# A change to a kernel

A Trainium2 kernel in raw Bass. Each change is traced through the code before it is run; then its result is given, and at the end why.

## The inputs

From the reference program:

~~~python
D_MODEL = 1024
BATCH = 1
SEQ = 256
DEPTH = 1
CHUNK = 64
EXPAND = 2
E_A = EXPAND * D_MODEL // 2
E_B = EXPAND * D_MODEL // 2
A_GROUPS = 8
A_BLOCK = 128
B_GROUPS = 8
CONV_WIDTH = 31
PLE_DIM = 256
NORM_EPS = 1e-6
LN_EPS = 1e-5
N_IN = 3 * E_A + 3 * E_B + 2 * D_MODEL
SPLIT_IDX = [E_A, 2 * E_A, 3 * E_A, 3 * E_A + E_B, 3 * E_A + 2 * E_B,
             3 * E_A + 3 * E_B, 3 * E_A + 3 * E_B + D_MODEL]
HEAD_DIM = 64
N_HEADS_A = 8
N_HEADS_B = 8
D_A = N_HEADS_A * HEAD_DIM
D_B = N_HEADS_B * HEAD_DIM
N_IDX_HEADS = 8
IDX_DIM = 64
D_RNN = 512
N_RNN_BLOCKS = 8
RNN_BLOCK = D_RNN // N_RNN_BLOCKS
CONV_WIDTH_2 = 4
LRU_C = 8.0
D_FF = 4 * D_MODEL
MOBA_BLOCK = 256
MOBA_TOPK = 3
DSA_MAX_TOPK = 256
Q_BLOCK = 128
N_BUCKETS = 32
MAX_DISTANCE = 128
N_BRANCHES = 3
N_ATTN_HEADS = N_HEADS_A + N_HEADS_B
EPS = 1e-6
NEG = -1e30
D_IN = sum(IN_SPLITS)
IN_OFFSETS = tuple(int(o) for o in np.cumsum(IN_SPLITS)[:-1])
_drawn_inputs = setup_inputs
def setup_inputs(seed=0):
    out = dict(first_inputs(seed))
    for name, value in second_inputs(seed + 1).items():
        if name != "x":
            out[name + "_2"] = value
    return out
def setup_inputs(seed=0):
    import zlib
    import numpy as np
    out = dict(_drawn_inputs(seed))
    spreads = {}
    factors = {'b_in': 3.315,
     'a_ln_g': 3.936,
     'a_ln_b': 6.404,
     'b_conv_b': 4.24,
     'b_gn_g': 3.392,
     'b_gn_b': 6.577,
     'ple_norm_g': 9.977,
     'b_r_2': 8.0,
     'b_i_2': 7.289,
     'a_bs': 2.895}
    for name, (base, spread) in spreads.items():
        noise = np.random.default_rng([zlib.crc32(name.encode()), seed]).standard_normal(out[name].shape)
        drawn = base * np.exp(spread * noise) if base else spread * noise
        out[name] = __import__('jax').numpy.asarray(drawn.astype(out[name].dtype))
    for name, factor in factors.items():
        out[name] = (out[name] * factor).astype(out[name].dtype)
    return out
~~~

## The kernel

This version passes the check below. Parts that the changes do not touch are left out, as marked.

~~~python
import numpy as np
import concourse.bass as bass
from concourse import mybir
from contextlib import ExitStack
F32 = mybir.dt.float32
F32R = mybir.dt.float32r
ALU = mybir.AluOpType
ACT = mybir.ActivationFunctionType
P = 128
S = 256
D = 1024
KD = D // P
NR = S // P
# ... lines 14 to 16 left out
DH = 64
HEADS = 8
# ... lines 19 to 22 left out
COPIES = P // (2 * HEADS)
# ... lines 24 to 27 left out
IDX_SCALE = (HEADS ** -0.5) * (DH ** -0.5)
# ... lines 29 to 33 left out
def plan_units():
# ... lines 35 to 37 left out
    for kind, n in (("v", 4), ("u", 4), ("za", 4), ("zb", 4), ("ga", 4), ("gb", 4), ("pa", 4), ("pb", 4),
                    ("ple", 1), ("out", 4), ("ple2", 1), ("gate", 4), ("qi", 2), ("ki", 1), ("xc", 2),
                    ("yc", 2), ("kb", 2), ("qb", 2), ("vb", 2), ("qa", 2), ("ka", 2), ("va", 2),
                    ("g2", 12), ("pc2", 2), ("pb2", 2), ("pa2", 2), ("wo", 4), ("up", 1)):
# ... lines 42 to 46 left out
FIRST = {}
for _c, (_kind, _j) in enumerate(UNITS):
    if _j == 0:
        FIRST[_kind] = _c
ACT_DRAINS = ("ab", "ag", "v", "u", "za", "zb", "ga", "gb", "up")
DVE_DRAINS = ("pa", "pb", "out", "gate", "qi", "ki", "xc", "yc", "kb", "qb", "vb", "qa", "ka", "va", "g2",
              "pc2", "pb2", "pa2", "wo")
# ... lines 54 to 57 left out
IDX_AT = 54
# ... lines 59 to 62 left out
PAIRS = HEADS
# ... lines 64 to 79 left out
def block_program(nc, I, onehot, causal, scratch, out):
    ctx = ExitStack()
    with ctx:
# ... lines 83 to 155 left out
        ident = sb("ident", [P, P])
        ones = sb("ones", [P, P])
        ones_r = ones[:, :].bitcast(F32R)
        o128 = sb("o128", [P, P])
# ... lines 160 to 166 left out
        r_bc = sb("r_bc", [P, S])
        r8_bc = sb("r8_bc", [P, S])
        r2_bc = sb("r2_bc", [P, S])
        r3_bc = sb("r3_bc", [P, S])
        r_col = sb("r_col", [P, NR])
        wi = sb("wi", [P, NR, HEADS])
        top8 = sb("top8", [P, NR, HEADS])
# ... lines 174 to 182 left out
        wiT = r3_bc[DH:DH + HEADS, :]
# ... lines 184 to 189 left out
        sums = ctx.enter_context(nc.psum_tensor("sums", [P, 4, 512], F32))
        U = [sums[:, i, :] for i in range(SLOTS)]
        M = [ctx.enter_context(nc.psum_tensor(f"misc{i}", [P, 512], F32)) for i in range(4)] + [sums[:, 3, :]]
        names = """loaded0 loaded1 loaded2 wiT_ready wi_T wi_ready x_loaded0 x_loaded1 vec_loaded vec2_loaded early_loaded
# ... lines 194 to 198 left out
            ya_lo yb_hi yb_lo mg_hi mg_lo x1_hi x1_lo sq_ready ms_ready r1_std gate_sig x2_ready
            b2_hi b2_lo sq12 ms2_ready s2_std s3_pre s3_std rb_ready rcol_T rcol_ready gfree dots
# ... lines 201 to 210 left out
        Sm = sems
# ... lines 212 to 215 left out
        def ring_view(ring, c):
            kind = UNITS[c][0]
            if kind == "ki":
                return ring[:, c % SLOTS, :].rearrange("p (k n) -> p k n", k=KD)[:, :, 0:DH + HEADS]
            return ring[:, c % SLOTS, 0:unit_words(c)]
        off1 = {"u": 0, "v": 1024, "za": 2048, "ab": 3072, "ag": 4096, "zb": 5120, "ga": 6144, "gb": 7168}
        off2 = {"qa": 0, "ka": 512, "va": 1024, "qb": 1536, "kb": 2048, "vb": 2560, "qi": 3072, "ki": 3584,
                "wi": 3648, "xc": 3656, "yc": 4168, "g2": 4680}
        w1 = I["w_in"][0].rearrange("(k p) n -> p k n", p=P)
        w2 = I["w_in_2"][0].rearrange("(k p) n -> p k n", p=P)
        def unit_source(c):
# ... lines 227 to 234 left out
            if kind in ("pa2", "pb2", "pc2"):
# ... lines 236 to 244 left out
        def load_bias(eng, pair):
            head0 = HEADS + 2 * pair if pair < 4 else 2 * (pair - 4)
# ... lines 247 to 256 left out
        def _(sy):
# ... lines 258 to 260 left out
            def load(c):
# ... lines 262 to 266 left out
                k = {"ple": 2, "ple2": 2, "pa2": 4, "pb2": 4, "pc2": 4}.get(kind, KD)
                if kind == "ki":
                    dst = slot3(raw, c % SLOTS, KD)
                    sy.dma_start(dst[:, :, 0:DH + HEADS], w2[:, :, off2["ki"]:off2["ki"] + DH + HEADS]
# ... lines 271 to 277 left out
            for c in range(LOOP0):
# ... lines 279 to 298 left out
                if c == FIRST["wo"]:
                    sy.wait_ge(Sm["pv_mm"], 2 * HEADS)
# ... lines 301 to 331 left out
        def _(gp):
            for t, val in ((ident, 0.0), (ones, 1.0), (o128, 1.0 / P), (o1024, 1.0 / D)):
# ... lines 334 to 336 left out
            gp.affine_select(out=ident[:, :], in_=ident[:, :], compare_op=ALU.not_equal, fill=1.0, base=0,
# ... lines 338 to 349 left out
            for c in range(FIRST["gate"] + 1):
# ... lines 351 to 377 left out
                elif kind == "za":
# ... lines 379 to 394 left out
            for h in range(HEADS):
# ... lines 396 to 410 left out
        def _(act):
# ... lines 412 to 418 left out
            act.activation(table_probe[:, :], ones[0:1, 0:1], ACT.Sqrt)
# ... lines 420 to 452 left out
            def take_tmp():
# ... lines 454 to 457 left out
                elif n >= 11:
# ... lines 459 to 471 left out
            for c in range(1, FIRST["pa"] + 1):
# ... lines 473 to 479 left out
                elif kind == "ag":
                    drain_tiles(c - 1, tmp_tile(take_tmp()), ACT.Sigmoid, col)
                elif kind == "v":
# ... lines 483 to 488 left out
                elif kind == "u":
                    drain_tiles(c - 1, lambda n, j=j: u_act[:, 2 * j + n, :], ACT.Gelu_apprx_tanh, col)
                elif kind == "za":
                    drain_tiles(c - 1, tmp_tile(take_tmp()), ACT.Silu, col)
                elif kind == "zb":
                    drain_tiles(c - 1, lambda n, j=j: z_b[:, 2 * j + n, :], ACT.Silu, col)
                elif kind == "ga":
                    act.wait_ge(Sm["ya_lo"], j + 1)
                    drain_tiles(c - 1, lambda n, j=j: gate_a[:, 2 * j + n, :], ACT.Sigmoid, col)
                elif kind == "gb":
# ... lines 499 to 551 left out
            act.activation(r3_bc[:, :], M[4][:, 0:S], ACT.Sqrt, bias=EPS).then_inc(Sm["r1_std"], 1)
# ... lines 553 to 556 left out
            for j in range(4):
# ... lines 558 to 561 left out
                act.wait_ge(Sm["x2_ready"], j + 1)
# ... lines 563 to 571 left out
            act.activation(r3_bc[:, :], r8_bc[:, :], ACT.Sqrt).then_inc(Sm["s3_std"], 1)
            act.activation(r2_bc[:, :], M[4][:, 0:S], ACT.Sqrt, bias=EPS).then_inc(Sm["s2_std"], 1)
            def relus(h):
                act.wait_ge(Sm["dots"], h + 1)
# ... lines 576 to 581 left out
                    act.activation(z[h % 2][:, cols], z[h % 2][:, cols], ACT.Exp, bias=nmx[:, h, r:r + 1],
                                   accum_out=rs[:, h, r:r + 1]).then_inc(Sm["exp_done"], 1)
            def copy_pT(h):
                act.wait_ge(Sm["t_mm"], h + 1)
                if h >= 2:
                    act.wait_ge(Sm["pv_mm"], h - 1)
                act.activation(pT[h % 2], M[2 + h % 2][:, 0:384], ACT.Copy).then_inc(Sm["pT_copied"], 1)
            def round_o(t):
                act.wait_ge(Sm["pv_mm"], 2 * (t + 1))
                act.activation(a_hi[:, t, :], M[4][:, S * (t % 2):S * (t % 2) + S], ACT.Copy
                               ).then_inc(Sm["o_hi"], 1)
            for c in range(FIRST["qi"] + 1, FIRST["pc2"] + 1):
                kind, j = UNITS[c - 1]
                hi(c + 2)
                if kind == "yc":
                    act.wait_ge(Sm["dve_drained"], drained_count(c - 1))
                    act.activation(yc[:, 2 * j:2 * j + 2, :], tmp[:, j, :].rearrange("p (t s) -> p t s", t=2),
                                   ACT.Gelu_apprx_tanh).then_inc(Sm["yc_act"], 1)
                if IDX_AT < c <= IDX_AT + 4:
                    for h in (2 * (c - IDX_AT - 1), 2 * (c - IDX_AT - 1) + 1):
                        relus(h)
                if c == LRU_AT + 1:
                    for t in range(NT):
                        act.wait_ge(Sm["ri_ready"], t + 1)
                        act.activation(lru_r[:, t, :], M[t][:, 0:S], ACT.Sigmoid, bias=vec2[:, D_BR + t:D_BR + t + 1])
                        act.activation(lru_i[:, t, :], M[t][:, S:2 * S], ACT.Sigmoid,
                                       bias=vec2[:, D_BI + t:D_BI + t + 1]).then_inc(Sm["ri_act"], 1)
                if c == LRU_AT + 2:
                    for t in range(NT):
                        col = sp[:, 7, t:t + 1]
                        if t == 0:
                            act.wait_ge(Sm["ri_act"], NT)
                            act.wait_ge(Sm["lam_ready"], 1)
                        act.activation(lru_a[:, t, :], lru_r[:, t, :], ACT.Exp, scale=col)
                        act.activation(lru_b[:, t, :], lru_r[:, t, :], ACT.Tanh, scale=col
                                       ).then_inc(Sm["lru_act"], 1)
                if c == LRU_AT + 3:
                    act.wait_ge(Sm["lru_dve"], 1)
                    act.activation(lru_b, lru_b, ACT.Sqrt, scale=-1.0).then_inc(Sm["lru_act"], 1)
                if c == LRU_AT + 5:
                    act.wait_ge(Sm["lru_dve"], 4)
                    act.activation(c_hi[:, :, :], lru_a, ACT.Copy).then_inc(Sm["yc_hi"], 1)
                if kind == "g2":
                    act.wait_ge(Sm["dve_drained"], drained_count(c - 1))
                    if j == 0:
                        act.wait_ge(Sm["yc_lo"], 1)
                    act.activation(gates2[:, 2 * j:2 * j + 2, :],
                                   tmp[:, j % 3, :].rearrange("p (t s) -> p t s", t=2), ACT.Tanh, scale=0.5
                                   ).then_inc(Sm["g_act"], 1)
                t, odd = divmod(c - HEAD_AT, 2)
                if not odd:
                    if 1 <= t <= PAIRS:
                        copy_pT(2 * t - 2)
                        copy_pT(2 * t - 1)
# ... lines 636 to 646 stand in the diff
                        act.wait_ge(Sm["mg_added"], 4 + n + 1)
                        act.activation(b_hi[:, 2 * n:2 * n + 2, :], merged[:, 2 * n:2 * n + 2, :], ACT.Copy,
                                       scale=0.5).then_inc(Sm["m2_hi"], 1)
                    hi(FIRST["pc2"] + 3 + j)
            for j in range(4):
                c = FIRST["wo"] + j
                act.wait_ge(Sm["dve_drained"], drained_count(c))
                for k in (2 * j, 2 * j + 1):
                    act.activation(a_hi[:, k, :], xT[:, k, :], ACT.Copy, scale=vec2[:, D_MLP + k:D_MLP + k + 1]
                                   ).then_inc(Sm["x4_hi"], 1)
                hi(c + 3)
            for b in range(4):
                act.wait_ge(Sm["x4T"], b + 1)
                act.activation(x4_rows[:, :, S * b:S * b + S].rearrange("p r (k s) -> p k r s", k=2),
                               M[b][:, :].rearrange("p (k r s) -> p k r s", k=2, r=NR), ACT.Copy
                               ).then_inc(Sm["x4_copied"], 1)
            act.wait_ge(Sm["x4_copied"], 4)
            for r in range(NR):
                act.activation(y_sq, x4_rows[:, r, :], ACT.Square, accum_out=ssq[:, r:r + 1]
                               ).then_inc(Sm["r4_ssq"], 1)
                act.wait_ge(Sm["r4_ssq"], r + 1)
            act.wait_ge(Sm["multiplied"], UP0 + 1)
            act.activation(tmp[:, 0, :], U[UP0 % SLOTS][:, :], ACT.Relu).then_inc(Sm["act_drained"], 1)
            act.wait_ge(Sm["sq_up"], 1)
            act.activation(b_hi[:, 0:2, :], tmp[:, 1, :].rearrange("p (t s) -> p t s", t=2), ACT.Copy
                           ).then_inc(Sm["h_hi"], 1)
            def hi_at(slot, count_loaded, count_mult):
                act.wait_ge(loaded[slot], count_loaded)
                act.wait_ge(Sm["multiplied"], count_mult)
                act.activation(whi[:, slot, :], raw[:, slot, :], ACT.Copy).then_inc(Sm["hi_ready"], 1)
            def loop_body(i, last=False):
                for q in range(PAIRS_A_TURN):
                    for half in range(2):
                        c = LOOP0 + 2 * q + half
                        n = c + 2
                        if not (last and n > LOOP0 + 6):
                            hi_at(n % SLOTS, 32 * i + 16 * (n // SLOTS + 1), 6 * i + (n - SLOTS + 1))
                        if half == 1:
                            act.wait_ge(Sm["multiplied"], 6 * i + c)
                            act.wait_ge(Sm["h_lo"], 3 * i + q + 1)
                            act.activation(tmp[:, 0, :].rearrange("p (t s) -> p t s", t=2), sums[:, 2:4, S:2 * S],
                                           ACT.Copy).then_inc(Sm["act_drained"], 1)
                            act.wait_ge(Sm["sq_up"], 3 * i + q + 2)
                            b = 2 * ((q + 1) % 3)
                            act.activation(b_hi[:, b:b + 2, :], tmp[:, 1, :].rearrange("p (t s) -> p t s", t=2),
                                           ACT.Copy).then_inc(Sm["h_hi"], 1)
            with act.Fori(0, LOOP_PAIRS // PAIRS_A_TURN - 1) as i:
                loop_body(i)
            loop_body(LOOP_PAIRS // PAIRS_A_TURN - 1, last=True)
            act.activation(table_probe[:, :], ones[0:1, 0:1], ACT.Sqrt)
            for r in range(NR):
                for half in range(2):
                    n = 2 * r + half
# ... lines 700 to 709 left out
        def _(ve):
# ... lines 711 to 870 left out
                ve.tensor_tensor(dst, two(U[c % SLOTS][:, :]), by, ALU.mult).then_inc(Sm["dve_drained"], 1)
# ... lines 872 to 903 left out
            ve.tensor_copy(heads_sb.rearrange("b (h a) -> b h a", a=COPIES),
                           relb_sb.rearrange("b (h a) -> b h a", a=1).to_broadcast([32, 2 * HEADS, COPIES])
# ... lines 906 to 925 left out
            for j in range(4):
# ... lines 927 to 932 left out
                ve.tensor_tensor(tiles, tiles, two(U[c % SLOTS][:, :]), ALU.add).then_inc(Sm["dve_drained"], 1)
# ... lines 934 to 944 left out
                elif j == 1:
                    log_terms(9, 7, 5)
                elif j == 2:
# ... lines 948 to 951 left out
            link(ve.reciprocal(r_bc[:, :], r3_bc[:, :]))
# ... lines 953 to 958 left out
            for j in range(4):
                c = FIRST["gate"] + j
                bc = r_bc[:, :].rearrange("p (a s) -> p a s", a=1).to_broadcast([P, 2, S])
                ve.wait_ge(Sm["multiplied"], c + 1)
                if j == 3:
                    ve.wait_ge(Sm["x2_ready"], 1)
# ... lines 965 to 972 left out
                ve.tensor_tensor(tiles, tiles, two(tmp[:, j % 3, :]), ALU.add).then_inc(Sm["x2_ready"], 1)
# ... lines 974 to 979 left out
            ve.reciprocal(r_bc[:, :], r3_bc[:, :]).then_inc(Sm["rb_ready"], 1)
            ve.wait_ge(Sm["rb_ready"], 1)
            link(ve.tensor_scalar(r8_bc[:, :], r_bc[:, :], DH ** -0.5, None, ALU.mult))
            bc = r_bc[:, :].rearrange("p (a s) -> p a s", a=1).to_broadcast([P, 2, S])
            bc8 = r8_bc[:, :].rearrange("p (a s) -> p a s", a=1).to_broadcast([P, 2, S])
            def score_step(h):
                ve.wait_ge(Sm["relu_done"], h + 1)
                for r, cols in ((1, slice(0, S)), (0, slice(S, S + P))):
                    if h == 0:
                        ve.wait_ge(Sm["wi_ready"], NR)
                        ve.tensor_scalar(score[:, cols], relu_t[0][:, cols], wi[:, r, 0:1], None, ALU.mult
                                         ).then_inc(Sm["sc_step"], 1)
                    else:
                        ve.wait_ge(Sm["sc_step"], 2 * h - (r == 1))
                        ve.scalar_tensor_tensor(score[:, cols], relu_t[h % 2][:, cols], wi[:, r, h:h + 1],
                                                score[:, cols], ALU.mult, ALU.add).then_inc(Sm["sc_step"], 1)
            topk = [0]
            def top_rounds(n):
                for _ in range(n):
                    i = topk[0]
                    topk[0] += 1
                    views = ((1, score[:, 0:S]), (0, score[:, S:S + P]))
                    for r, v in views:
                        ve.wait_ge(Sm["km_step"], 4 * i - (r == 1)) if i else ve.wait_ge(Sm["sc_step"], 18)
                        ve.max(top8[:, r, :], v).then_inc(Sm["km_step"], 1)
                    for r, v in views:
                        ve.wait_ge(Sm["km_step"], 4 * i + 2 - (r == 1))
                        ve.match_replace(v, top8[:, r, :], v, TAKEN).then_inc(Sm["km_step"], 1)
            def logits(h):
                ve.wait_ge(Sm["s_mm"], h + 1)
                pair = h // 2
                if h < HEADS:
                    ve.wait_ge(Sm["bkm_ready"], 2 * (h + 1))
                    b1, b0 = bkm[h % 2][:, 0:S], bkm[h % 2][:, S:S + P]
                else:
                    wait_bias(ve, pair)
                    bt = bias_t[:, pair % 2, h % 2, :]
                    b1, b0 = bt, bt[:, P:S]
                if h >= 2:
                    ve.wait_ge(Sm["t_mm"], h - 1)
                for r, cols, b in ((1, slice(0, S), b1), (0, slice(S, S + P), b0)):
                    ve.tensor_tensor_reduce(out=z[h % 2][:, cols], in0=M[h % 2][:, cols], in1=b, scale=1.0,
                                            scalar=-3.4e38, op0=ALU.add, op1=ALU.max, accum_out=mx[:, h, r:r + 1]
                                            ).then_inc(Sm["mx_ready"], 1)
                ve.wait_ge(Sm["mx_ready"], 2 * (h + 1))
                ve.tensor_scalar(nmx[:, h, :], mx[:, h, :], -1.0, None, ALU.mult).then_inc(Sm["z_ready"], 1)
            def normalise(h):
                ve.wait_ge(Sm["exp_done"], 2 * (h + 1))
                link(ve.reciprocal(rr[:, h, :], rs[:, h, :]))
                for r, cols in ((1, slice(0, S)), (0, slice(S, S + P))):
                    ve.tensor_scalar(z[h % 2][:, cols], z[h % 2][:, cols], rr[:, h, r:r + 1], None, ALU.mult
                                     ).then_inc(Sm["p_ready"], 1)
            def lo_o(t):
                ve.wait_ge(Sm["o_hi"], t + 1)
                split_lo(a_lo[:, t, :], M[4][:, S * (t % 2):S * (t % 2) + S], a_hi[:, t, :], "o_lo")
            for c in range(FIRST["qi"] + 1, FIRST["pc2"] + 1):
                kind, j = UNITS[c - 1]
                lo(c + 2)
                d = c - 1
                if kind == "qi":
                    drain(d, qi[:, 2 * j:2 * j + 2, :], bc)
                elif kind == "ki":
                    ve.wait_ge(Sm["multiplied"], d + 1)
                    for half in range(2):
                        ve.tensor_tensor(ki[DH * half:DH * half + DH, :], U[d % SLOTS][0:DH, 0:S], r_bc[0:DH, :],
                                         ALU.mult)
                    ve.tensor_copy(wiT, U[d % SLOTS][DH:DH + HEADS, 0:S]).then_inc(Sm["dve_drained"], 1)
                elif kind == "xc":
                    if j == 0:
                        ve.memset(xc[:, :, 0:TAPS2 - 1], 0.0).then_inc(Sm["xcc_ready"], 1)
# ... lines 1050 to 1059 stand in the diff
                    drain(d, two(tmp[:, j, :]), bc)
                elif kind in ("kb", "ka", "qb", "qa"):
                    dst = {"kb": kb, "ka": ka, "qb": qb, "qa": qa}[kind]
                    if kind == "qa" and j == 0:
                        ve.wait_ge(Sm["ri_ready"], NT)
                        ve.wait_ge(Sm["km_ready"], 1)
                    drain(d, dst[:, 2 * j:2 * j + 2, :], bc8 if kind[0] == "q" else bc)
                elif kind in ("vb", "va"):
                    dst = vb if kind == "vb" else va
                    ve.wait_ge(Sm["multiplied"], d + 1)
                    for r in range(NR):
                        ins = ve.tensor_scalar(dst[:, r, S * j:S * j + S], U[d % SLOTS][:, S * r:S * r + S],
                                               r_col[:, r:r + 1], None, ALU.mult)
                    ins.then_inc(Sm["dve_drained"], 1)
                elif kind == "g2":
                    if j >= 3:
                        ve.wait_ge(Sm["g_act"], j - 2)
                    elif j == 0:
                        ve.wait_ge(Sm["yc_act"], 2)
                    drain(d, two(tmp[:, j % 3, :]), bc)
                if c == X3_AT:
                    ve.wait_ge(Sm["s2_std"], 1)
                    link(ve.reciprocal(r2_bc[:, :], r2_bc[:, :]))
                if X3_AT < c <= X3_AT + KD:
                    k = c - X3_AT - 1
                    ve.scalar_tensor_tensor(xT[:, k, :], xT[:, k, :], col(vec, C_FIN + k), r2_bc[:, :],
                                            ALU.mult, ALU.mult).then_inc(Sm["x3_ready"], 1)
                if IDX_AT < c <= IDX_AT + 4:
                    for h in (2 * (c - IDX_AT - 1), 2 * (c - IDX_AT - 1) + 1):
                        score_step(h)
                if c == IDX_AT + 4:
                    for r, cols in ((1, slice(0, S)), (0, slice(S, S + P))):
                        ve.wait_ge(Sm["sc_step"], 16)
                        ve.wait_ge(Sm["late_loaded"], 16 * 7)
                        ve.scalar_tensor_tensor(score[:, cols], score[:, cols], IDX_SCALE, causal_sb[:, cols],
                                                ALU.mult, ALU.add).then_inc(Sm["sc_step"], 1)
                if kind == "xc" and j == 1:
                    ve.wait_ge(Sm["xcc_ready"], 1)
                    ve.wait_ge(Sm["dve_drained"], drained_count(d))
                    for k in range(TAPS2):
                        for t in range(NT):
                            if k == 0:
                                ve.tensor_scalar(xcc[:, t, :], xc[:, t, 0:S], col(vec2, D_CW2 + t),
                                                 col(vec2, D_CB2 + t), ALU.mult, ALU.add
                                                 ).then_inc(Sm["xcc_ready"], 1)
                            else:
                                ve.wait_ge(Sm["xcc_ready"], NT * (k - 1) + t + 2)
                                ve.scalar_tensor_tensor(xcc[:, t, :], xc[:, t, k:k + S],
                                                        col(vec2, D_CW2 + NT * k + t), xcc[:, t, :], ALU.mult,
                                                        ALU.add).then_inc(Sm["xcc_ready"], 1)
                if TOP_AT <= c < TOP_AT + 4:
                    top_rounds(KEEP // 8 // 4)
                if c == TOP_AT + 4:
                    ve.wait_ge(Sm["km_step"], 4 * (KEEP // 8))
                    ve.tensor_scalar(keep, score, -2e38, NEG, ALU.is_gt, ALU.mult).then_inc(Sm["km_ready"], 2)
                if c == LRU_AT + 2:
                    ve.wait_ge(Sm["lru_act"], NT)
                    ve.wait_ge(Sm["ri_act"], NT)
                    link(ve.tensor_tensor(lru_r, lru_a, lru_a, ALU.mult))
                    ve.scalar_tensor_tensor(lru_b, lru_r, 1.0, lru_b, ALU.add, ALU.mult
                                            ).then_inc(Sm["lru_dve"], 1)
                    ve.tensor_tensor(lru_i, lru_i, xcc, ALU.mult).then_inc(Sm["lru_dve"], 1)
                if c == LRU_AT + 4:
                    ve.wait_ge(Sm["lru_act"], NT + 1)
                    link(ve.tensor_tensor(lru_i, lru_i, lru_b, ALU.mult))
                    for t in range(NT):
                        ins = ve.tensor_tensor_scan(lru_r[:, t, :], lru_a[:, t, :], lru_i[:, t, :], 0.0,
                                                    ALU.mult, ALU.add)
                    ins.then_inc(Sm["lru_dve"], 1)
                    ve.wait_ge(Sm["lru_dve"], 3)
                    ve.wait_ge(Sm["yc_act"], 2)
                    ve.tensor_tensor(lru_a, lru_r, yc, ALU.mult).then_inc(Sm["lru_dve"], 1)
                if c == LRU_AT + 5:
                    ve.wait_ge(Sm["yc_hi"], 1)
                    split_lo(c_lo[:, :, :], lru_a, c_hi[:, :, :], "yc_lo")
                t, odd = divmod(c - HEAD_AT, 2)
                if not odd:
                    if 0 <= t < PAIRS:
                        logits(2 * t)
                        logits(2 * t + 1)
                elif t >= 0:
# ... lines 1141 to 1148 stand in the diff
                c = FIRST["pc2"] + n
                g0 = KD * {"pc2": 2, "pb2": 1, "pa2": 0}[kind]
                ve.wait_ge(Sm["multiplied"], c + 1)
                for half in range(2):
                    t = 4 * j + 2 * half
                    src = U[c % SLOTS] if half == 0 else M[c % SLOTS]
                    tiles = merged[:, t:t + 2, :]
                    by = gates2[:, g0 + t:g0 + t + 2, :]
                    dst = tiles if kind == "pc2" else two(tmp[:, half, :])
                    ins = ve.scalar_tensor_tensor(dst, by, 1.0, two(src[:, :]), ALU.add, ALU.mult)
                    if half == 0:
                        chain[0] += 1
                        ins.then_inc(Sm["vchain"], 1)
                    else:
                        ins.then_inc(Sm["dve_drained"], 1)
                if kind != "pc2":
                    for half in range(2):
                        t = 4 * j + 2 * half
                        tiles = merged[:, t:t + 2, :]
                        if half == 0:
                            ve.wait_ge(Sm["vchain"], chain[0])
                        else:
                            ve.wait_ge(Sm["dve_drained"], drained_count(c))
                        ins = ve.tensor_tensor(tiles, tiles, two(tmp[:, half, :]), ALU.add)
                        if kind == "pb2":
                            link(ins)
                        else:
                            ins.then_inc(Sm["mg_added"], 1)
                    if kind == "pa2":
                        for half in range(2):
                            t = 4 * j + 2 * half
                            ve.wait_ge(Sm["m2_hi"], 2 * j + half + 1)
                            ve.scalar_tensor_tensor(b_lo[:, t:t + 2, :], merged[:, t:t + 2, :], 0.5,
                                                    b_hi[:, t:t + 2, :].bitcast(F32), ALU.mult, ALU.subtract
                                                    ).then_inc(Sm["m2_lo"], 1)
                else:
# ... lines 1185 to 1190 stand in the diff
                tiles = xT[:, 2 * j:2 * j + 2, :]
                if j == 0:
                    ve.wait_ge(Sm["x3_ready"], KD)
                ve.tensor_tensor(tiles, tiles, two(U[c % SLOTS][:, :]), ALU.add).then_inc(Sm["dve_drained"], 1)
                for k in (2 * j, 2 * j + 1):
                    ve.wait_ge(Sm["x4_hi"], k + 1)
                    ve.scalar_tensor_tensor(a_lo[:, k, :], xT[:, k, :], col(vec2, D_MLP + k),
                                            a_hi[:, k, :].bitcast(F32), ALU.mult, ALU.subtract
                                            ).then_inc(Sm["x4_lo"], 1)
                if j < 2:
                    lo(c + 3)
            lo(UP0 + 1)
            lo(UP0 + 2)
            ve.wait_ge(Sm["r4_ssq"], NR)
            link(ve.tensor_scalar(rinv[:, :], ssq[:, :], 1.0 / D, EPS, ALU.mult, ALU.add))
            ve.reciprocal(rr[:, 0, :], rinv[:, :]).then_inc(Sm["r4_ready"], 1)
            act0 = drained_count(UP0)
            def square_lo(count, slot):
                ve.wait_ge(Sm["h_hi"], count)
                split_lo(b_lo[:, 2 * slot:2 * slot + 2, :], two(tmp[:, 1, :]), b_hi[:, 2 * slot:2 * slot + 2, :],
                         "h_lo")
            ve.wait_ge(Sm["act_drained"], act0)
            ve.tensor_tensor(tmp[:, 1, :], tmp[:, 0, :], tmp[:, 0, :], ALU.mult).then_inc(Sm["sq_up"], 1)
            square_lo(1, 0)
            def relu_squares(drained, summed, count, slot):
                ve.wait_ge(Sm["act_drained"], drained)
                ve.tensor_tensor(two(tmp[:, 0, :]), sums[:, 2:4, 0:S], two(tmp[:, 0, :]), ALU.add
                                 ).then_inc(Sm["up_summed"], 1)
                ve.wait_ge(Sm["up_summed"], summed)
                ve.scalar_tensor_tensor(tmp[:, 1, :], tmp[:, 0, :], 0.0, tmp[:, 0, :], ALU.max, ALU.mult
                                        ).then_inc(Sm["sq_up"], 1)
                square_lo(count, slot)
            def loop_body(i, last=False):
                for q in range(PAIRS_A_TURN):
                    for half in range(2):
                        c = LOOP0 + 2 * q + half
                        if half == 1:
                            relu_squares(3 * i + (act0 + q + 1), 3 * i + (q + 1), 3 * i + (q + 2), (q + 1) % 3)
                        n = c + 2
                        if not (last and n > LOOP0 + 6):
                            ve.wait_ge(Sm["hi_ready"], 6 * i + (n + 1))
                            ve.tensor_tensor(wlo[:, n % SLOTS, :], raw[:, n % SLOTS, :],
                                             whi[:, n % SLOTS, :].bitcast(F32), ALU.subtract
                                             ).then_inc(Sm["lo_ready"], 1)
            with ve.Fori(0, LOOP_PAIRS // PAIRS_A_TURN - 1) as i:
                loop_body(i)
            loop_body(LOOP_PAIRS // PAIRS_A_TURN - 1, last=True)
            ve.wait_ge(Sm["r4_ready"], 1)
            ve.wait_ge(Sm["x4_copied"], 4)
            ve.wait_ge(Sm["late_loaded"], 16 * 8)
            for r in range(NR):
                for half in range(2):
                    n, cols = 2 * r + half, slice(512 * half, 512 * half + 512)
# ... lines 1244 to 1258 left out
        def _(pe):
            def rows_T(src, k, r, dst):
                return pe.transpose(dst, src[:, r, P * k:P * k + P], ident[:, :])
# ... lines 1262 to 1344 left out
            def conv_mean(b):
# ... lines 1346 to 1350 left out
                for t in range(NT):
                    ins = pe.matmul(M[t // 2][:, S * (t % 2):S * (t % 2) + S], o128[:, :], conv[:, 4 * b + t, :],
# ... lines 1353 to 1368 left out
            for c in range(FIRST["pa"]):
# ... lines 1370 to 1374 left out
                elif c == 0:
# ... lines 1376 to 1378 left out
                if c == 8:
                    pe.wait_ge(Sm["wsT_sb"], 1)
                    for h in range(2):
                        pe.matmul(M[2 + h][:, :], ones[:, :], wsT[:, 4 * h:4 * h + 4, :], start=True, stop=True
# ... lines 1383 to 1437 left out
            def mean_squares():
                pe.wait_ge(Sm["r1_std"], 1)
                pe.wait_ge(Sm["x2_ready"], 1)
                for dst, sq, summed in ((M[4], sq1, "sq1_summed"), (M[0], sq2, "sq2_summed")):
                    pe.wait_ge(Sm[summed], 3)
                    for k in range(2):
                        ins = pe.matmul(dst[:, 0:S], o1024[:, :], sq[:, k, :], start=k == 0, stop=k == 1)
                ins.then_inc(Sm["ms2_ready"], 1)
            arriving([FIRST["qi"], FIRST["qi"] + 1], b_hi, b_lo, arrival("b2_hi", "b2_lo"), between=mean_squares)
            halves = [slice(0, DH), slice(DH, 2 * DH)]
            def dots(pair):
                if pair >= 2:
                    pe.wait_ge(Sm["relu_done"], 2 * (pair - 1))
                banks = [M[(2 * pair) % 4], M[(2 * pair + 1) % 4]]
                for bank, q in zip(banks, halves):
                    pe.matmul(bank[:, 0:S], qi[q, pair, P:S], ki[q, :], start=True, stop=True)
                for bank, q in zip(banks, halves):
                    pe.matmul(bank[:, S:S + P], qi[q, pair, 0:P], ki[q, 0:P], start=True, stop=True
                              ).then_inc(Sm["dots"], 1)
            def scores(t):
                q_, k_ = (qb, kb) if t < PAIRS // 2 else (qa, ka)
                ht = t % (PAIRS // 2)
                if t in (0, PAIRS // 2):
                    pe.wait_ge(Sm["dve_drained"], drained_count(FIRST["vb" if t == 0 else "va"] + 1))
                if t >= 1:
                    pe.wait_ge(Sm["z_ready"], 2 * t)
                else:
                    pe.wait_ge(Sm["ri_act"], NT)
                for n, q in enumerate(halves):
                    pe.matmul(M[n][:, 0:S], q_[q, ht, P:S], k_[q, ht, :], start=True, stop=True)
                for n, q in enumerate(halves):
                    pe.matmul(M[n][:, S:S + P], q_[q, ht, 0:P], k_[q, ht, 0:P], start=True, stop=True
                              ).then_inc(Sm["s_mm"], 1)
            def probs_T(t):
                if t >= 1:
                    pe.wait_ge(Sm["pT_copied"], 2 * t)
                for n in range(2):
                    pe.wait_ge(Sm["p_ready"], 2 * (2 * t + n + 1))
                    for m, at in enumerate((S, 0, P)):
                        ins = pe.transpose(M[2 + n][:, P * m:P * m + P], z[n][:, at:at + P], ident[:, :])
                    ins.then_inc(Sm["t_mm"], 1)
            def values(t):
                v, head = (vb, 2 * t) if t < PAIRS // 2 else (va, 2 * t - HEADS)
                cols = [slice(DH * (head + n), DH * (head + n) + DH) for n in range(2)]
                pe.wait_ge(Sm["pT_copied"], 2 * (t + 1))
                if t >= 1:
                    pe.wait_ge(Sm["o_lo"], t)
                a = S * (t % 2)
                for n, q in enumerate(halves):
                    pe.matmul(M[4][q, a:a + S], v[:, 0, cols[n]], pT[n][:, 0:S], start=True, stop=False)
                for n, q in enumerate(halves):
                    pe.matmul(M[4][q, a + P:a + S], v[:, 1, cols[n]], pT[n][:, S:S + P], start=False, stop=True
                              ).then_inc(Sm["pv_mm"], 1)
# ... lines 1491 to 1502 stand in the diff
                    rows_out(c, b_hi, b_lo)
                elif kind == "ki":
                    begin(c)
                    product(U[c % SLOTS][0:DH + HEADS, 0:S], weights(c % SLOTS, KD, 0, DH + HEADS), tiles(b_hi, b_lo), KD
                            ).then_inc(Sm["multiplied"], 1)
                else:
# ... lines 1509 to 1531 stand in the diff
                    pe.wait_ge(Sm["late_loaded"], 16 * 7)
                    for t in range(NT):
                        for w in range(2):
                            ins = pe.matmul(M[t][:, S * w:S * w + S], w_gates[:, w, t, :], xcc[:, t, :], start=True,
                                            stop=True)
                        ins.then_inc(Sm["ri_ready"], 1)
                attention(c)
            def branch(c, h, l, t0):
                begin(c)
                if c >= FIRST["pc2"] + SLOTS:
                    pe.wait_ge(Sm["dve_drained"], drained_count(c - SLOTS))
                for n in range(4):
                    bank = (U if n < 2 else M)[c % SLOTS]
                    ins = product(bank[:, S * (n % 2):S * (n % 2) + S], weights(c % SLOTS, 4, P * n, P * n + P),
                                  tiles(h, l, t0), 4)
# ... lines 1547 to 1554 stand in the diff
            pe.wait_ge(Sm["o_lo"], 8)
            branch(FIRST["pa2"], a_hi, a_lo, 4)
            branch(FIRST["pa2"] + 1, a_hi, a_lo, 4)
            arriving([FIRST["wo"], FIRST["wo"] + 1], b_hi, b_lo, arrival("m2_hi", "m2_lo", 2), early=4)
            for j in range(2, 4):
                columns(FIRST["wo"] + j, b_hi, b_lo)
            def residual_T():
                pe.wait_ge(Sm["dve_drained"], drained_count(FIRST["wo"] + 3))
                for k in range(KD):
                    for r in range(NR):
                        at = S * (k % 2) + P * r
                        ins = pe.transpose(M[k // 2][:, at:at + P], xT[:, k, P * r:P * r + P], ident[:, :])
                    if k % 2:
                        ins.then_inc(Sm["x4T"], 1)
            def up_block(slot):
                for n in range(2):
                    bank, wt = sums[:, 2 + n, :], weights(slot, KD, P * n, P * n + P)
                    for k in range(KD):
                        wh, wl = wt(k)
                        pe.matmul(bank.rearrange("p (b s) -> p b s", b=2), wh, a_parts[:, :, k, :], start=k == 0,
                                  stop=False, skip_group_check=True)
                        ins = pe.matmul(bank[:, 0:S], wl, a_hi[:, k, :], start=False, stop=k == KD - 1,
                                        skip_group_check=True)
                ins.then_inc(Sm["multiplied"], 1)
            def down_block(slot, h0, first, last):
                wh = whi[:, slot, :].rearrange("p (k n) -> p k n", k=2)
                wl = wlo[:, slot, :].rearrange("p (k n) -> p k n", k=2)
                for r in range(NR):
                    rows = slice(P * r, P * r + P)
                    for half in range(2):
                        cols = slice(512 * half, 512 * half + 512)
                        dst = M[2 * r + half][:, :]
                        for k in range(2):
                            hh, hl = b_hi[:, h0 + k, rows], b_lo[:, h0 + k, rows]
                            pe.matmul(dst, hh, wh[:, k, cols], start=first and k == 0, stop=False,
                                      skip_group_check=True)
                            pe.matmul(dst, hl, wh[:, k, cols], start=False, stop=False, skip_group_check=True)
                            ins = pe.matmul(dst, hh, wl[:, k, cols], start=False, stop=last and k == 1,
                                            skip_group_check=True)
                        if last:
                            ins.then_inc(Sm["y_mm"], 1)
                if not last:
                    ins.then_inc(Sm["multiplied"], 1)
            arriving([UP0], a_hi, a_lo, arrival("x4_hi", "x4_lo"), between=residual_T)
            def pairs(i, first=False):
                for q in range(PAIRS_A_TURN):
                    c = LOOP0 + 2 * q
                    pe.wait_ge(Sm["lo_ready"], 6 * i + lo_count(c))
                    if not (first and q == 0):
                        pe.wait_ge(Sm["up_summed"], 3 * i + q)
                    up_block(c % SLOTS)
                    if first and q == 0:
                        pe.wait_ge(Sm["x4_copied"], 4)
                    pe.wait_ge(Sm["lo_ready"], 6 * i + lo_count(c + 1))
# ... lines 1609 to 1630 left out
    row, key = np.arange(P)[:, None], np.arange(S)[None, :]
    one = np.where(key <= P + row, 0.0, NEG)
# ... lines 1633 to 1652 left out
~~~

## The check

Each version is built for the chip and then run in the instruction-level simulator with its race detector on. The run must end, and the outputs must be finite and agree with the reference within bounds. A version can fail by a data race, a semaphore race, a deadlock, NaN or inf, wrong values, a read of memory that it has not written, or a refusal by the build. The simulator fills memory that was never written with NaN and refuses most reads of bytes that still belong to an earlier tile.

## Change 1, to the kernel above

~~~diff
--- before.py
+++ after.py
@@ -636,11 +636,13 @@
                     if 0 <= t < PAIRS:
                         exps(2 * t)
                         exps(2 * t + 1)
-                elif 1 <= t <= PAIRS:
-                    round_o(t - 1)
+                elif 2 <= t <= PAIRS:
+                    round_o(t - 2)
             for j in range(6):
                 if j < 4:
                     hi(FIRST["pc2"] + 3 + j)
+                if j == 1:
+                    round_o(PAIRS - 1)
                 if j >= 4:
                     for half in range(2):
                         n = 2 * (j - 4) + half
@@ -1050,10 +1052,10 @@
                     else:
                         ve.wait_ge(Sm["rcol_T"], 1)
                         ve.wait_ge(Sm["wi_T"], 1)
-                        ve.tensor_copy(r_col[:, :], M[3][:, 0:NR]).then_inc(Sm["rcol_ready"], 1)
+                        ve.tensor_copy(r_col[:, :], M[4][:, 0:NR]).then_inc(Sm["rcol_ready"], 1)
                         ve.wait_ge(Sm["rcol_ready"], 1)
                         for r in range(NR):
-                            ve.tensor_scalar(wi[:, r, :], M[2][:, HEADS * r:HEADS * (r + 1)], r_col[:, r:r + 1],
+                            ve.tensor_scalar(wi[:, r, :], M[4][:, HEADS * (r + 1):HEADS * (r + 2)], r_col[:, r:r + 1],
                                              None, ALU.mult).then_inc(Sm["wi_ready"], 1)
                     drain(d, xc[:, 2 * j:2 * j + 2, TAPS2 - 1:TAPS2 - 1 + S], bc)
                 elif kind == "yc":
@@ -1141,8 +1143,8 @@
                     if t < PAIRS:
                         normalise(2 * t)
                         normalise(2 * t + 1)
-                    if 1 <= t <= PAIRS:
-                        lo_o(t - 1)
+                    if 2 <= t <= PAIRS:
+                        lo_o(t - 2)
             ve.wait_ge(Sm["g_act"], 12)
             for n in range(6):
                 kind, j = UNITS[FIRST["pc2"] + n]
@@ -1185,6 +1187,8 @@
                     ve.wait_ge(Sm["vchain"], chain[0])
                     ve.wait_ge(Sm["dve_drained"], drained_count(c))
                 lo(c + 3)
+                if n == 1:
+                    lo_o(PAIRS - 1)
             for j in range(4):
                 c = FIRST["wo"] + j
                 ve.wait_ge(Sm["multiplied"], c + 1)
@@ -1491,12 +1495,12 @@
             def attention(c):
                 t, odd = divmod(c - HEAD_AT, 2)
                 if not odd:
+                    if 2 <= t <= PAIRS + 1:
+                        values(t - 2)
                     if 1 <= t <= PAIRS:
                         probs_T(t - 1)
                     if 0 <= t < PAIRS:
                         scores(t)
-                elif 1 <= t <= PAIRS:
-                    values(t - 1)
             for c in range(FIRST["ki"], FIRST["pc2"]):
                 kind, j = UNITS[c]
                 if kind in ("vb", "va"):
@@ -1509,23 +1513,23 @@
                     columns(c, b_hi, b_lo)
                 if c == FIRST["ki"] + 2:
                     pe.wait_ge(Sm["rb_ready"], 1)
-                    pe.wait_ge(Sm["x2_ready"], 4)
+                    pe.wait_ge(Sm["s2_std"], 1)
                     for r in range(NR):
-                        ins = pe.matmul(M[3][:, r:r + 1], r_bc[0:1, P * r:P * r + P], ones[0:1, 0:1], start=True,
+                        ins = pe.matmul(M[4][:, r:r + 1], r_bc[0:1, P * r:P * r + P], ones[0:1, 0:1], start=True,
                                         stop=True)
                     ins.then_inc(Sm["rcol_T"], 1)
                 if c == FIRST["ki"] + 2:
                     pe.wait_ge(Sm["dve_drained"], drained_count(FIRST["ki"]))
                     for r in range(NR):
-                        ins = pe.transpose(M[2][:, HEADS * r:HEADS * (r + 1)], wiT[:, P * r:P * r + P],
+                        ins = pe.transpose(M[4][:, HEADS * (r + 1):HEADS * (r + 2)], wiT[:, P * r:P * r + P],
                                            ident[DH:DH + HEADS, DH:DH + HEADS])
                     ins.then_inc(Sm["wi_T"], 1)
                 if IDX_AT <= c < IDX_AT + 4:
-                    if c == IDX_AT + 1:
-                        pe.wait_ge(Sm["wi_ready"], NR)
                     if c == IDX_AT:
                         pe.wait_ge(Sm["dve_drained"], drained_count(FIRST["ki"]))
-                    dots(c - IDX_AT)
+                    if (c - IDX_AT) % 2 == 0:
+                        dots(c - IDX_AT)
+                        dots(c - IDX_AT + 1)
                 if c == LRU_AT:
                     pe.wait_ge(Sm["relu_done"], HEADS)
                     pe.wait_ge(Sm["xcc_ready"], 1 + NT * TAPS2)
@@ -1547,8 +1551,8 @@
                 ins.then_inc(Sm["multiplied"], 1)
             pe.wait_ge(Sm["yc_lo"], 1)
             branch(FIRST["pc2"], c_hi, c_lo, 0)
-            attention(FIRST["pc2"])
             branch(FIRST["pc2"] + 1, c_hi, c_lo, 0)
+            attention(FIRST["pc2"] + 1)
             pe.wait_ge(Sm["o_lo"], 4)
             branch(FIRST["pb2"], a_hi, a_lo, 0)
             branch(FIRST["pb2"] + 1, a_hi, a_lo, 0)
~~~

### Trace

**Step 1. Hunks in order.**
- ACT, attention loop: `round_o(t - 1)` at odd t 1..8 becomes `round_o(t - 2)` at odd t 2..8. `round_o(PAIRS - 1)` is added at j == 1 of the tail loop. Touches M[4], a_hi, pv_mm, o_hi.
- DVE, xc j == 1: r_col and wi are read from M[4] columns 0:2 and 8:24, formerly from M[3] and M[2].
- DVE, attention: `lo_o(t - 2)` for t 2..8.
- DVE, tail: `lo_o(PAIRS - 1)` after n == 1.
- PE, attention: values moves from odd to even t, as `values(t - 2)` before probs_T and scores.
- PE, c == ki+2: outputs go to M[4]; the wait on x2_ready 4 becomes s2_std 1; the wait on wi_ready is removed; dots run two pairs at a time.
- PE, tail: `attention(FIRST["pc2"])` becomes `attention(FIRST["pc2"] + 1)`, after the second branch.

**Step 2. Numbering.** The definition of HEAD_AT is left out. The old program needed values(7) at odd t = 8, and its last call was attention(pc2), so HEAD_AT + 17 = pc2 fits. With the ab and ag units counted, qi = 50, ki = 52, xc = 53..54 (IDX_AT = 54 = ki+2), yc = 55..56, g2 = 69..80, pc2 = 81..82, pb2 = 83..84, pa2 = 85..86, wo = 87, and HEAD_AT = 64. Then attention(82) has t = 9 even, which gives values(7). Calls at 68, 70, ..., 80 give values(0) to values(6). Each runs once. The skipped attention(81) is odd and would do nothing.

**Step 3. Is M[4] free at c = 54?** Its earlier tenant is mean_squares, `M[4][:, 0:S]`, read by ACT in the Sqrt that increments s2_std. PE now waits `s2_std` ≥ 1, so that read is complete. Another read of M[4] could hide in the DVE part before s3_pre; that part feeds s3_std, then rb_ready, and PE waits on rb_ready as well. Both readers precede the write.

**Step 4. Is the dropped x2_ready 4 lost?** ACT waits `x2_ready, j + 1` for j = 0..3 before the s2_std instruction. s2_std therefore implies x2_ready ≥ 4, so M[2] and M[3] are no less protected than before.

**Step 5. Contents of M[4].** The matmuls write columns 0 and 1 and the transposes write 8:16 and 16:24. DVE reads 0:2, 8:16 and 16:24, and the indices agree. The PSUM page of the Trainium skill says a start flag clears written bits over the bank and quadrants but leaves data. Nothing accumulates here, so r_col survives the transposes. DVE waits both rcol_T and wi_T before its first read, so no PE write of this group meets a DVE read in the bank. Shapes and the identity slice are unchanged.

**Step 6. Who writes M[4] next, with wi_ready no longer waited on by PE?** That is values(0) at c = 68. Score step 0 on DVE waits `wi_ready, NR`, and r_col's copy was waited through rcol_ready. Later DVE increments, p_ready among them, gate probs_T(0), then pT_copied 2, which values(0) waits on. The reads are ordered before the write.

**Step 7. dots.** At c = 54, dots(0) takes M[0], M[1] and dots(1) takes M[2], M[3], neither holding wi or r_col now. qi and ki are covered by `dve_drained` of ki. At c = 56, dots(2) waits relu_done 2 and dots(3) waits relu_done 4. ACT makes relus 0, 1 at c = 55 and 2, 3 at c = 56; relus(2), (3) need dots 3 and 4, already given at c = 54. ACT at 56 first does hi(58), needing chunk 55, and the yc activation, needing chunk 55 drained. DVE at 55 supplies score steps 0 and 1 once wi_T is up. PE has issued chunk 56 before blocking, so no one in that ring needs PE to go further. Relus 4, 5 at ACT 57 need dots 5, 6 from PE 56. No cycle.

**Step 8. values/copy ring, first trip.** PE at 68: values(0) waits pT_copied 2 (ACT at 66), then probs_T(1) waits pT_copied 2 and p_ready 6 and 8 (DVE at 67). ACT at 68: copy_pT(2) waits t_mm 3 and pv_mm 1; copy_pT(3) waits pv_mm 2. Both come from PE at 68 with values first, so there is no circle. pT[0] is overwritten only after head 0's last product. ACT at 69: round_o(0) waits pv_mm 2; DVE at 69: lo_o(0).

**Step 9. Middle and last trip.** PE at 74: values(3) waits pT_copied 8 (ACT 72) and o_lo 3, which is lo_o(2) at DVE 73. PE at 80: values(6) waits pT_copied 14 (ACT 78) and o_lo 6 (DVE 79). probs_T(7) follows, and ACT at 80 copies 14 and 15 after pv_mm 13 and 14. At 81 come round_o(6) and lo_o(6).

**Step 10. Do M[4] accesses collide?** values(t) waits `o_lo, t`, so lo_o(t-1) is complete, and that itself followed o_hi. round_o(t) waits pv_mm 2(t+1), the last increment of values(t). PE, ACT and DVE take the bank one after another, whichever half is used.

**Step 11. Tail.** Branch 81 writes U[0], M[0]; branch 82 writes U[1], M[1]. Scores of heads 14 and 15 in M[0] and M[1] were read before p_ready, which probs_T(7) waited on. The transposes in M[2], M[3] are still live until copy_pT(14), (15). M[2] is next written by branch 83, after values(7) waited pT_copied 16. Had branch 82 used M[2], this would break; 82 % 3 = 1.

**Step 12. Tail deadlock?** ACT: hi(84), hi(85) (needs chunk 82 multiplied), then round_o(7) on pv_mm 16. PE gives chunk 82, then values(7), which needs o_lo 7 from DVE 81. DVE: n = 0, lo(84); n = 1, lo(85), lo_o(7) on o_hi 8. Branch 83 needs lo(83), done at DVE 81; branch 84 needs lo(84) and drain of 81; branch 85 needs o_lo 8 and lo(85). Neither round_o(7) nor lo_o(7) depends on branch 83. SP's wait on pv_mm 16 at wo only comes later. No cycle. a_hi tiles 0..3 for pb2 are covered by o_lo 4, which is reached early.

**Step 13. Longer lives.** pT, va and vb are read about one chunk later. DVE's second pc2 drain writes merged[4:8] after multiplied 83, which formerly followed values(7) and now precedes it. If merged aliased va or pT that would race. The first pc2 write to merged was never ordered after values(7), so its first half cannot share those bytes in a passing version; the allocation of the rest is left out. gates2 against vb is equally unprinted. No printed line shows an overlap.

**Step 14. Weighing.** All printed counts, banks and orders close. The riskiest new access is the r_col/wi use of M[4], closed by `pe.wait_ge(Sm["s2_std"], 1)` and by the o_lo and pT_copied waits in values. What remains is unseen aliasing. The forecast is a pass.

Verdict before the run: it passes the check (chance of passing: 80 in 100).

### Result

The version failed with a data race.

~~~text
PsumBankConflict: PSUM bank conflict (core 0): PE WRITE(sums) and the earlier PE WRITE(sums) both use PSUM bank 3, partitions 0-31, and nothing orders them: the earlier instruction is PE instruction #2643 and engine PE is only synchronized with PE instructions through #2545. PSUM collision: two Tensor Engine matmuls from different row tiles (stationary operands at SBUF partitions 0 and 64, tiling mode 32x128) write the same PSUM bank quadrant (partitions 0-127 and 0-127) without ordering. The PE array runs different row tiles of one tiling mode concurrently; on trn2 this is NRT error 1004 (PSUM_COLLISION) at 4 or more fp32 columns per matmul and silently wrong sums at 1-2 columns.
Prior Instruction I-5984 :  PE Matmult out=[dt.float32@sums_set+1537:[[2048, 128], [1, 1]]] in=[dt.float32@s_ones_set:[[128, 1], [1, 1]], dt.float32@s_r_bc_set+128:[[256, 1], [1, 128]]] start_tensor_calc=True stop_tensor_calc=True tile_size=(32, 128) tile_position=(0, 0)  update:S[rcol_T]++1
Current Instruction I-5986 :  PE Matmult wait:S[dve_drained]>=19 out=[dt.float32@sums_set+1544:[[2048, 128], [1, 8]]] in=[dt.float32@s_ident_set+8256:[[128, 8], [1, 8]], dt.float32@s_r3_bc_set+16384:[[256, 8], [1, 128]]] start_tensor_calc=True stop_tensor_calc=True is_transpose=True tile_size=(32, 128) tile_position=(64, 0) 
~~~

## Trying a fix

The message names two PE writes to bank 3 of `sums`, which is M[4]. The earlier is the second r_col matmul, whose one-row operands start at partition 0 (tile position (0, 0)); the current one is the first wi transpose, whose operands start at partition DH = 64 (tile position (64, 0)). Before the change they wrote M[3] and M[2]. The edit that sends the transpose to `M[4][:, HEADS * (r + 1):HEADS * (r + 2)]` puts both row tiles in one bank, and queue order does not separate row tiles. The transpose waits only for `dve_drained` 19, which does not cover the matmul. A repair can make PE wait for the last matmul's completion before the first transpose. Waiting for `rcol_T` 1 there does this and keeps both results in M[4]. The printed dots and scores give each bank one row half.

~~~diff
--- before.py
+++ after.py
@@ -1521,4 +1521,5 @@
                 if c == FIRST["ki"] + 2:
                     pe.wait_ge(Sm["dve_drained"], drained_count(FIRST["ki"]))
+                    pe.wait_ge(Sm["rcol_T"], 1)
                     for r in range(NR):
                         ins = pe.transpose(M[4][:, HEADS * (r + 1):HEADS * (r + 2)], wiT[:, P * r:P * r + P],
~~~

The last r_col matmul raises `rcol_T` to 1 on completion, and the earlier one uses the same row tile, so both are finished before a transpose starts. The increment stands ahead of the wait in PE's own stream and depends on nothing later, so no deadlock arises. No count changes. The remaining risk is a fault hidden behind this one, chiefly memory shared with pT, va or `merged` in left-out allocations, whose lifetimes the change moves. A pass is likelier. Chance of passing: 80 in 100.

The patched version passed the check.

The run confirms that a completion wait between the two row tiles clears the report and that no second fault lay behind it in the simulator; the patched version was not run on a chip. The patch cures the fault: the added wait on `rcol_T` orders the transposes behind the matmuls. It gives up only their possible overlap in the PE array and keeps every part of change 1. No other printed place needs the same wait.

## Why change 1 failed

The message states the rule, and the PSUM page of the Trainium skill says the same: different row tiles may not write one bank and quadrant at the same time, disjoint columns included. Before change 1 the separate destinations `M[3]` and `M[2]` protected these lines, with no wait needed.

A chip is exposed too: the page measured error 1004 at 4 or more columns and silently wrong sums at 1 to 2. This pair has widths 1 and 8; whether these two overlap on silicon was not run.

The trace in hindsight. Step 5 went wrong at "so r_col survives the transposes": that nothing accumulates does not give it, since a collision can spoil either write. "Shapes and the identity slice are unchanged" is true but does not settle the matter. The step checked columns, written bits and the DVE reader, but never asked whether two PE writes into one bank may run together. The start partitions of the operands were the thing to compare; the same unchanged shapes had been harmless only because the destinations were two banks.

Step 10 considered collisions in M[4] only among values, round_o and lo_o, and its "PE, ACT and DVE take the bank one after another" does not cover PE against PE. Step 14 is false where it says "All printed counts, banks and orders close": the waits it names for the use of M[4] by r_col and wi do not order the transposes behind the r_col matmuls.

Step 13 says the first pc2 write to merged "was never ordered after values(7)", and rests on that to argue about aliasing. The printed code contradicts it: before change 1, DVE ran `lo_o(t - 1)` with t = 8 in its attention loop, before the first pc2 drain. That lo_o(7) waits `o_hi` 8, which ACT's `round_o(7)` gives only after `pv_mm` 16, so every pc2 write to merged followed values(7). Change 1 moves lo_o(7) after n == 1 and drops that order, so the old version's pass does not rule out aliasing for the first half. The patched version keeps the later place of lo_o(7) and passed with the race detector on, so no such race showed. The point is unrelated to the failure.

To carry over. When a change moves small matmuls or transposes with fewer than 128 contraction rows into a shared PSUM bank, compare the start partitions of their stationary and moving operands: different row tiles of one tiling mode that write the same quadrant of one bank need a completion wait or an explicit drain between them, or separate banks, even at disjoint columns.
